# A change to a kernel

A Trainium2 kernel in raw Bass for eight cores. Each change is traced through the code before it is run; then its result is given, and at the end why.

## The inputs

From the reference program:

~~~python
D_MODEL = 1024
BATCH = 16
SEQ = 2048
DEPTH = 2
CHUNK = 64
D_PLE = 256
EPS = 1e-6
A_HEADS = 8
A_HEAD_DIM = 64
A_WIDTH = A_HEADS * A_HEAD_DIM
A_LEFT_CHUNKS = 8
A_BAND = (A_LEFT_CHUNKS + 1) * CHUNK
REL_MAX = 128
B_HEADS = 4
B_NOPE = 128
B_ROPE = 64
B_VDIM = 128
B_WIDTH = B_HEADS * B_VDIM
Q_LORA = 256
KV_LORA = 128
ROPE_THETA = 10000.0
Q_BLOCK = 128
MAX_POS_OFFSET = 4096
D_MIX = A_WIDTH + B_WIDTH
IN_SIZES = (A_WIDTH, A_WIDTH, A_WIDTH, A_WIDTH, Q_LORA, KV_LORA, B_ROPE, B_WIDTH)
D_IN = 4 * A_WIDTH + Q_LORA + KV_LORA + B_ROPE + B_WIDTH
kernel_name = "hybrid_chunked_relpos_mla_trunk"
def setup_inputs(seed: int = 0) -> dict:
    key = jax.random.key(seed)
    ks = jax.random.split(key, 20)
    f32 = jnp.float32
    nrm = lambda k, shape, fan_in: jax.random.normal(k, shape, f32) * (fan_in ** -0.5)
    gain = lambda k, shape: 1.0 + 0.05 * jax.random.normal(k, shape, f32)
    x = jax.random.normal(ks[0], (BATCH, SEQ, D_MODEL), f32)
    p = jax.random.normal(ks[1], (DEPTH, BATCH, SEQ, D_PLE), f32)
    offs = jax.random.randint(ks[2], (BATCH, 1), 0, MAX_POS_OFFSET, dtype=jnp.int32)
    positions = (jnp.arange(SEQ, dtype=jnp.int32)[None, :] + offs).astype(jnp.int32)
    return {
        "x": x,
        "p": p,
        "positions": positions,
        "norm_mix": gain(ks[3], (DEPTH, D_MODEL)),
        "w_in": nrm(ks[4], (DEPTH, D_MODEL, D_IN), D_MODEL),
        "rel_bias": 0.5 * jax.random.normal(ks[5], (DEPTH, A_HEADS, 2 * REL_MAX + 1), f32),
        "g_q": gain(ks[6], (DEPTH, Q_LORA)),
        "w_uq": nrm(ks[7], (DEPTH, Q_LORA, B_HEADS * (B_NOPE + B_ROPE)), Q_LORA),
        "g_kv": gain(ks[8], (DEPTH, KV_LORA)),
        "w_ukv": nrm(ks[9], (DEPTH, KV_LORA, B_HEADS * (B_NOPE + B_VDIM)), KV_LORA),
        "w_out": nrm(ks[10], (DEPTH, D_MIX, D_MODEL), D_MIX),
        "norm_ple": gain(ks[11], (DEPTH, D_MODEL)),
        "w_pe": nrm(ks[12], (DEPTH, D_PLE, D_MODEL), D_PLE),
        "w_pg": nrm(ks[13], (DEPTH, D_MODEL, D_MODEL), D_MODEL),
        "b_pg": 0.02 * jax.random.normal(ks[14], (DEPTH, D_MODEL), f32),
        "norm_final": gain(ks[15], (D_MODEL,)),
    }
~~~

## The kernel

This version passes the check below. Parts that the changes do not touch are left out, as marked.

~~~python
import contextlib
import numpy as np
import concourse.bass as bass
import concourse.mybir as mybir
from concourse.bass_utils import run_bass_kernel_spmd
F32 = mybir.dt.float32
BF16 = mybir.dt.bfloat16
I32 = mybir.dt.int32
AF = mybir.ActivationFunctionType
ALU = mybir.AluOpType
NCORES = 8
SEQ = 2048
DM = 1024
NSL = 4
SL = 512
NG = 8
# ... lines 17 to 19 left out
TWO_PI_HI = 6.28125
TWO_PI_LO = 0.0019353071795864769
PI = float(np.pi)
T_QA, T_KA, T_VA, T_GA, T_CQ, T_CKV, T_KR, T_GB = 0, 4, 8, 12, 16, 18, 19, 20
NTILE = 24
W1_ORDER = (16, 18, 20, 22, 8, 10, 4, 6, 0, 2, 12, 14)
# ... lines 26 to 31 left out
class Counts:
# ... lines 33 to 36 left out
    def up(self, name, *key):
        self.value[name] = self.value.get(name, 0) + 1
        self.when[(name,) + key] = self.value[name]
        return self.handles.get(name), 1
    def landed(self, name, *key):
        self.value[name] = self.value.get(name, 0) + 16
        self.when[(name,) + key] = self.value[name]
        return self.handles.get(name), 16
    def same(self, name, key, other):
        self.when[(name,) + key] = self.when[(name,) + other]
    def at(self, name, *key):
        return name, self.when[(name,) + key] if self.handles else 1
class NoInstruction:
    def then_inc(self, sem, n):
        return self
class Stream:
# ... lines 53 to 57 left out
    def wait_ge(self, name, value):
        if self.h is None or self.passed.get(name, 0) >= value:
            return
        self.passed[name] = value
        if self.next_wait is not None and self.next_wait[0] != name:
            self.h.wait_ge(self.counts.handles[self.next_wait[0]], self.next_wait[1])
        self.next_wait = (name, value)
# ... lines 65 to 84 left out
    def tt(self, out, in0, in1, op):
        return self.place(lambda h: h.tensor_tensor(out=out, in0=in0, in1=in1, op=op))
    def ts(self, out, in0, s1, op0, s2=None, op1=None):
        if op1 is None:
            return self.place(lambda h: h.tensor_scalar(out=out, in0=in0, scalar1=s1, scalar2=None, op0=op0))
        return self.place(lambda h: h.tensor_scalar(out=out, in0=in0, scalar1=s1, scalar2=s2, op0=op0, op1=op1))
    def stt(self, out, in0, scalar, in1, op0, op1):
        return self.place(lambda h: h.scalar_tensor_tensor(out=out, in0=in0, scalar=scalar, in1=in1, op0=op0, op1=op1))
# ... lines 93 to 96 left out
    def fill(self, out, value):
        return self.place(lambda h: h.memset(out, value))
# ... lines 99 to 101 left out
    def dma(self, out, in_):
        return self.place(lambda h: h.dma_start(out=out, in_=in_))
# ... lines 104 to 120 left out
    for hh in range(8):
# ... lines 122 to 130 left out
class Pace:
# ... lines 132 to 195 left out
        elif s[0] in ("atail", "btail"):
# ... lines 197 to 207 left out
    def fill(self, attention, other, last=True):
        i = j = 0
        while i < len(attention) or (last and j < len(other)):
            if i < len(attention) and (j == len(other) or self.when(attention[i]) <= self.pe + self.SLACK):
                self.attend(attention[i])
                i += 1
            else:
                self.spend(*other[j])
                j += 1
        return other[j:]
# ... lines 218 to 220 left out
    after = [[] for _ in range(nu + 8)]
    last_a = max(k for k in range(nu) if units[k][0] == "a")
    for k, (kind, hh, j, last) in enumerate(units):
# ... lines 224 to 238 left out
def project_steps(l, n):
    def z(tile):
        act = 0.0 if tile == T_KR or T_KA <= tile < T_VA else 1.0 if l == 0 and T_CQ <= tile < T_CKV else 0.5
        return [(0.86, 0.0, [("z", l, n, tile, 0)]), (0.86, act, [("z", l, n, tile, 1)])]
# ... lines 243 to 289 stand in the diff
def wide_steps(l):
    if l == 0:
        order = [(g, n, c) for g, n in ((1, 0), (0, 2), (1, 1), (0, 3), (1, 2), (1, 3)) for c in range(8)]
        for n in range(4, NG, 2):
            order += [(0, n + i, c) for i in range(2) for c in range(8)] + [(1, n + i, c) for i in range(2) for c in range(8)]
    else:
        order = [(1, 0, c) for c in range(8)]
        for n in range(2, NG):
# ... lines 298 to 300 left out
    def put(i, *s):
        first = s[0][0] in ("gate", "out")
        later.setdefault((i, 0 if first else 1), []).extend(s)
    for i, (gated, n, c) in enumerate(order):
# ... lines 305 to 335 left out
        if c == 7:
# ... lines 337 to 344 left out
            if l == 1:
                put(i + 6, ("frow", l, n))
                for c2 in range(8):
                    put(i + 7 + c2, ("final", l, n, c2))
                    if n + 4 < NG and c2 % 2 == 1:
                        put(i + 10 + c2, ("hload", l, n + 4, c2 // 2))
    out = [("bload", 1, 0)] if l == 0 else []
    out += [("emb", l, 1)] + [("mload", l, 3)] + [("hload", l, 3, k) for k in range(4)]
    for i in sorted(later):
# ... lines 354 to 362 stand in the diff
            steps += s
        for n in range(1, NG):
            ta, tb = attention_steps(l, n - 1)
            one, two = project_steps(l, n)
            steps.append(("xload", l, n + 1) if n + 1 < NG else ("w2", l, 0))
            pace = Pace()
            pace.fill(tb, pace.fill(ta, one, False) + two)
# ... lines 370 to 374 left out
        for c in range(8):
            more = [("gsum", l, 0, 2 * c), ("gsum", l, 0, 2 * c + 1)] if c < 4 else []
# ... lines 377 to 396 left out
        kind = s[0]
# ... lines 398 to 400 left out
        elif kind in ("lsum", "absorb"):
            take(s, 0, ROUND_BANKS)
        elif kind in ("scores", "atail", "btail", "bmix", "lq", "ltr", "xsum"):
# ... lines 404 to 407 left out
        elif kind in ("xrow", "lrow"):
# ... lines 409 to 411 left out
        elif kind in ("out", "gate", "grow", "frow"):
# ... lines 413 to 421 left out
def build_program():
    nc = bass.Bass("TRN2", target_bir_lowering=False)
    def din(name, shape, dt):
        return nc.dram_tensor(name, shape, dt, kind="ExternalInput").ap()
    def dscr(name, shape, dt):
        return nc.dram_tensor(name, shape, dt, kind="Internal").ap()
    x_d = din("x", [2, NSL, 128, 8, SL], F32)
    p_d = din("p", [2, 2, NSL, 128, 2, SL], F32)
    pos_d = din("pos", [2, SEQ], I32)
# ... lines 431 to 433 left out
    w_uv_d = din("w_uv", [2, 128, 512], F32)
# ... lines 435 to 441 left out
    rope_d = dscr("ropes", [NG, 96, SL], F32)
# ... lines 443 to 446 left out
    BANK = banks(PLAN)
# ... lines 448 to 452 left out
    with top:
        PSA = top.enter_context(nc.psum_tensor("psa", [128, 8 * 512], F32))
        PS = [PSA[:, i * 512:(i + 1) * 512] for i in range(8)]
# ... lines 456 to 459 left out
        wuv = SB("wuv", [128, 512], BF16)
        HB = SB("hb", [128, 2 * 4096], BF16)
        QB = SB("qb", [128, 2 * 4096], BF16)
        SG = SB("sg", [128, 3 * 2048], BF16)
        KA = SB("ka", [128, 4096], BF16)
        QA = SB("qa", [128, 4096], BF16)
        VA = SB("va", [128, 2, 4, 520], BF16)
        CKT = SB("ckt", [128, 5, 1024], BF16)
        CKV = SB("ckvt", [128, 20, 130], BF16)
        ONA = SB("ona", [128, 2048], BF16)
        ONB = SB("onb", [128, 2048], BF16)
        MX = SB("mx", [128, 8, 512], BF16)
        PTB = SB("pt", [128, 4096], BF16)
        SC = SB("sc", [128, 8192], BF16)
        CS = SB("cs", [128, 2, 512], F32)
        XS = SB("xs", [128, 4096], BF16)
        RB = SB("rb", [128, 2, 512], F32)
        SQ = SB("sq", [128, 4, 512], BF16)
# ... lines 478 to 493 left out
        gfin, invf = par[:, 70:78], par[:, 78:79]
# ... lines 495 to 504 left out
        MXf = MX[:, :, :].rearrange("p a b -> p (a b)")
# ... lines 506 to 508 left out
        qav = QA[:, :].rearrange("p (c k t) -> p c k t", c=4, k=2)
        CQN = [ptv(6), ptv(7)]
        SQ2 = [ONB[:, i * 512:(i + 1) * 512] for i in range(4)]
        HBUF = [[2, 3, 0, 1, 0, 1, 0, 1], [2, 3, 0, 1, 2, 3, 0, 1]]
# ... lines 513 to 537 left out
        def absorb_src(l):
            if l == 0:
                return CKT[:, 3, :], CKT[:, 4, 0:512]
            return CS[:, 0, :].bitcast(BF16), CS[:, 1, 0:256].bitcast(BF16)
        def bc_last(ap2d, n):
            return bass.AP(ap2d.tensor, ap2d.offset, [list(ap2d.ap[0]), list(ap2d.ap[1]), [0, n]])
        def bc_col(ap1, n):
            return bass.AP(ap1.tensor, ap1.offset, [list(ap1.ap[0]), [0, n]])
        def spread_rows(i, k):
            return bass.AP(rows_d.tensor, rows_d[i * 8 + k * 4, 0:1].offset, [[0, 128], [1, SL]])
# ... lines 548 to 563 stand in the diff
        for s in PLAN:
            if s[0] in ("xrow", "lrow", "grow") and s not in (("xrow", 0, 0), ("lrow", 0, 0)):
                ROW[s] = (len(ROW) % 2, len(ROW) % 12)
        STAT = {}
        turn = 0
        for s in PLAN:
            if s[0] in ("lsum", "gstat") or s[:2] == ("fstat", 1) or (s[0] == "xsum" and s[:2] + (0,) not in STAT and
# ... lines 571 to 577 left out
        C = Counts()
        def tensor_program(h):
            pe = Stream(h, C)
            free = {}
# ... lines 582 to 651 left out
            for s in PLAN:
# ... lines 653 to 691 left out
                elif kind == "lsum":
# ... lines 693 to 695 left out
                    for j in range(4):
                        for i in range(2):
                            pe.wait_ge(*(C.at("dproj", l, n, "sq", i) if l > 0 else C.at("aproj", l, n, "sq", i)))
                            sq = SQ[:, i, :] if l > 0 else CQN[i]
# ... lines 700 to 880 left out
        def scalar_program(h):
# ... lines 882 to 892 left out
            def row_copy(s, m, bank):
# ... lines 894 to 897 left out
                ac.act(RWO[0:m, w, :], PS[bank][0:m, 0:128], AF.Copy).then_inc(*C.up("arow", *s))
                rows_sent[w] = (f"row{w}",) + s
            for s in PLAN:
# ... lines 901 to 907 stand in the diff
                    if l > 0:
                        ac.wait_ge(*C.at("dmul", l - 1, NG - 1, "last"))
                    ac.wait_ge(*C.at("dpar"))
# ... lines 911 to 919 left out
                    ac.wait_ge(*C.at(xstage_sem(0, n, c), "sq", 0, n, c))
# ... lines 921 to 965 left out
                elif kind == "ltr":
                    _, l, n = s
                    ac.wait_ge(*C.at("plat", *s))
                    ac.act(CKV[:, n % 5 * 4:n % 5 * 4 + 4, 0:128], PSB[BANK[s]][:, 0:512].rearrange("p (j d) -> p j d", d=128),
                           AF.Copy).then_inc(*C.up("aproj", l, n, "ckv"))
                elif kind == "lq" and s[3] % 2 == 0:
# ... lines 972 to 978 stand in the diff
                elif kind == "scores":
                    _, l, n, k = s
                    u, hh, j, _ = UNITS[n][k]
# ... lines 982 to 1017 left out
                        ac.wait_ge(*C.at("dwide", "final", 1, s[2] - 1, 7))
                    ac.wait_ge(*C.at("prow", *s))
                    ac.act(RB[:, 1, :], PS[BANK[s]], AF.Copy).then_inc(*C.up("arow", *s))
# ... lines 1021 to 1057 stand in the diff
                dv.wait_ge(*C.at("arope", i))
                dv.ts(neg, tab[:, 0:512], -1.0, ALU.mult).then_inc(*C.up("drope", i, "neg"))
            def gate(l, n, tile, bank, f):
                out = SG[:, (tile - T_GA) * 512:(tile - T_GA + 1) * 512]
                if tile >= T_GB:
                    a = (1 + n % 2) * 2048 + (tile - T_GB) * 512
                    out = SG[:, a:a + 512]
                    if n >= 2:
                        dv.wait_ge(*C.at("dmix", l, n - 2, 4 + tile - T_GB))
# ... lines 1067 to 1069 left out
                dv.stt(out, scf(f), 1.0, PS[bank], ALU.add, ALU.mult).then_inc(*C.up("dproj", l, n, tile))
            turn = 0
            for s in PLAN:
                kind = s[0]
                if kind == "begin":
                    dv.wait_ge(*C.at("gmem", "ident"))
                    dv.copy(ident_b[:], ident_f[:]).then_inc(*C.up("dpar", 0))
                    dv.wait_ge(*C.at("par", 0))
# ... lines 1078 to 1084 stand in the diff
                    _, l, g = s
                    if g == 0:
                        if l > 0:
                            dv.wait_ge(*C.at("dmul", l - 1, NG - 1, "last"))
                        dv.fill(EB[:, :, 0:128], 1.0).then_inc(*C.up("dbias", l, 0))
                    else:
                        dv.wait_ge(*C.at("dbias", l, 0))
                        dv.fill(EB[0:64, :, 64:128], 0.0).then_inc(*C.up("dbias", l, 1))
                        dv.wait_ge(*C.at("abias", l, 1, 3))
                        dv.fill(EB[64:128, :, 128:192], 0.0).then_inc(*C.up("dbias", l, 2))
                elif kind == "xsum":
                    _, n, half = s
                    k = STAT[s]
                    src = PS[BANK[s]][:, 0:4]
# ... lines 1099 to 1115 left out
                    dv.wait_ge(*C.at(xstage_sem(l, n, c), "use", l, n, c))
                    dv.stt(hbv(n % 2, c), xstage(l, n, c), gmix[:, l, c:c + 1], rb, ALU.mult, ALU.mult).then_inc(*C.up("dnorm", l, n, c))
                elif kind == "z":
# ... lines 1119 to 1130 left out
                    elif tile == T_KR:
                        if (l, n) != (0, 0):
                            dv.wait_ge(*C.at("dproj", *slab_before(l, n), "qr", 1, 1))
                        dv.wait_ge(*C.at("cs0", l, n))
                        dv.wait_ge(*C.at("pz", l, n, tile))
                        dv.tt(scf(5)[0:64, :], PS[bank][0:64, :], CS[0:64, 0, :], ALU.mult).then_inc(*C.up("dproj", l, n, "kr", 0))
                        dv.wait_ge(*C.at("cs1", l, n))
                        dv.tt(scf(6)[0:64, :], PS[bank][64:128, :], CS[64:128, 1, :], ALU.mult).then_inc(*C.up("dproj", l, n, tile))
                    elif T_KA <= tile < T_VA:
# ... lines 1140 to 1145 stand in the diff
                        if n == 0:
                            dv.wait_ge(*C.at("gmem", "qa", l))
                        dv.wait_ge(*C.at("pz", l, n, tile))
                        dv.copy(qav[64:128, tile, 1, :], PS[bank][64:128, :]).then_inc(*C.up("dproj", l, n, tile))
# ... lines 1150 to 1152 left out
                elif kind == "lsum":
                    k = STAT[s]
                    src = PS[BANK[s]]
# ... lines 1156 to 1158 left out
                elif kind == "lnorm":
                    _, l, n = s
                    r = ("lrow", l, n)
                    first = (l, n) == (0, 0)
# ... lines 1163 to 1172 left out
                elif kind == "krt":
                    _, l, n, h0 = s
                    dv.wait_ge(*C.at("dproj", l, n, T_KR))
                    dv.tt(CKT[h0:h0 + 64, n % 5, 512:1024], scf(5)[0:64, :], scf(6)[0:64, :], ALU.add).then_inc(
                        *C.up("dproj", l, n, "krt", h0))
                elif kind == "lq" and s[3] % 2 == 1:
                    _, l, n, hh = s
# ... lines 1180 to 1186 stand in the diff
                    _, l, n, pp = s
                    dv.wait_ge(*(C.at("dproj", l, n, "krt", 64) if pp == 0 else C.at("dproj", l, n, "qr", 0, 1)))
                    for k2 in range(2):
                        dv.wait_ge(*C.at("plat", *s, k2))
                        dv.tt(scf(5 + k2), PS[BANK[s + (k2,)]], CS[:, k2, :], ALU.mult).then_inc(*C.up("dproj", l, n, "turn", pp, k2))
                    dv.wait_ge(*C.at("dproj", l, n, "turn", pp, 1))
                    for k2 in range(2):
                        h0, a = k2 * 64, n % 2 * 4096 + 2048 + (2 * pp + k2) * 512
                        if n < 2:
                            dv.wait_ge(*C.at("gmem", "qb", l, n))
# ... lines 1197 to 1210 left out
                elif kind == "values":
# ... lines 1212 to 1214 left out
                    if u == "a" and last:
# ... lines 1216 to 1220 left out
                        dv.tt(ONA[:, :].rearrange("p (q d) -> p q d", d=512)[:, :, hh * 64:(hh + 1) * 64], ov[:, :, 0:64],
                              bc_last(r, 64), ALU.mult).then_inc(*C.up("dacc", l, n, "a", hh))
                    elif u == "b" and j in (4 * t + 1, 4 * t + 3):
                        g, o = (j - 4 * t) // 2, hh % 2
# ... lines 1225 to 1230 stand in the diff
                        dv.tt(ONB[:, a:a + 256].rearrange("p (q d) -> p q d", d=128), ov[:, :, 0:128], bc_last(r, 128),
                              ALU.mult).then_inc(*C.up("dacc", l, n, "b", hh, g))
                elif kind == "atail":
# ... lines 1234 to 1236 left out
                    if (l, n) == (1, 0):
                        dv.wait_ge(*C.at("dnorm", l, 0, 7))
# ... lines 1239 to 1284 left out
        def pool_program(h):
            po = Stream(h, C)
            before = [None]
            def alone():
                if before[0]:
                    po.wait_ge(*before[0])
# ... lines 1291 to 1299 left out
            def input_weights(l, tiles):
                for a in tiles:
                    if l > 0:
                        b = 2 + a // 8 if a < 16 else None
                        if b:
                            po.wait_ge(*C.at("awide", "fsq", 0, b - 2, 7))
                            for k in range(4):
                                po.wait_ge(*C.at(f"st{b}_{k}", 0, b - 2, 2 * k + 1))
# ... lines 1308 to 1313 stand in the diff
                po.dma(uk, w_uk_d[l].rearrange("p h d -> p (h d)")).then_inc(*C.landed("uk", l))
                po.dma(wqr[:, :, :], w_qr_d[l]).then_inc(*C.landed("wqr", l))
            rows_used = [None, None]
            masked = 0
            for s in PLAN:
                kind = s[0]
                if kind == "begin":
                    alone()
                    po.fill(ident_f[:], 1.0).then_inc(*C.up("gmem", "i0"))
# ... lines 1323 to 1327 left out
                    po.fill(ones_b[:], 1.0).then_inc(*C.up("gmem", "ones"))
                    before[0] = C.at("gmem", "ones")
                    alone()
                    po.fill(nhalf[:], -0.5).then_inc(*C.up("gmem", "nhalf"))
                    before[0] = C.at("gmem", "nhalf")
                    alone()
                    po.fill(RWC[:, :, :], 0.0).then_inc(*C.up("gmem", "rwc"))
                    before[0] = C.at("gmem", "rwc")
# ... lines 1336 to 1342 stand in the diff
                        r = rcs[:, STAT["xsum", 0, 0], 0:4]
                        po.wait_ge(*C.at("dstat", "xsum", 0, 1))
# ... lines 1345 to 1373 stand in the diff
                        r = rcs[:, STAT[s], :]
                        po.wait_ge(*C.at("dstat", *s))
                        alone()
                        po.tt(r, r, nhalf[:, :], ALU.pow).then_inc(*C.up("gpow", "lrow", 0, 0))
                        before[0] = C.at("gpow", "lrow", 0, 0)
                    else:
                        pow_rows(("lrow", l, n), rcs[:, STAT[s], :], ("dstat",) + s)
# ... lines 1381 to 1399 left out
                elif kind == "w2":
# ... lines 1401 to 1408 left out
                    po.dma(QB[:, 0:4096], w_pg_d[l].rearrange("p c n -> p (c n)")[:, 0:4096]).then_inc(*C.landed("wpg0", l))
                    po.dma(XS[:, :], w_pg_d[l].rearrange("p c n -> p (c n)")[:, 4096:8192]).then_inc(*C.landed("wpg1", l))
                    po.wait_ge(*C.at("dmix", l, NG - 2, 7))
                    po.dma(SG[:, 2048:4096], w_pe_d[l].rearrange("p c n -> p (c n)")).then_inc(*C.landed("wpe", l))
                elif kind == "emb":
                    _, l, n = s
                    if n >= 2:
                        po.wait_ge(*C.at("pwide", "emit", l, n - 2, 7))
                    elif n == 1:
# ... lines 1418 to 1430 stand in the diff
                        input_weights(1, W1_ORDER[k:k + 1])
                    elif k == 12:
                        latent_weights(1)
                    else:
                        po.dma(wuv[:], w_uv_d[1]).then_inc(*C.landed("wuv", 1))
                elif kind == "pads":
                    po.wait_ge(*C.at("pwide", "gate", 0, NG - 1, 7))
                    for i in range(2):
                        for hh in range(4):
                            h0, a = 64 if hh % 2 == 0 else 0, i * 4096 + 2048 + hh * 512
# ... lines 1441 to 1458 left out
        def sync_program(h):
# ... lines 1460 to 1462 left out
            def load_x(l, n, c, use):
                src = x_d[n // NSL, n % NSL, :, c, :] if l == 0 else h1_d[n, :, c, :]
# ... lines 1465 to 1467 left out
            def send_row(s, m, outs):
# ... lines 1469 to 1473 left out
                sp.dma(rows_d[i * 8:i * 8 + m, :], RWO[0:m, w, :]).then_inc(*C.landed(f"row{w}", *s))
                sp.wait_ge(*C.at(f"row{w}", *s))
                for k, out in enumerate(outs):
                    sp.dma(out, spread_rows(i, k)).then_inc(*C.landed(f"in{w}_{k}", *s))
                row_turn[i] = ((w, s), len(outs))
            for s in PLAN:
# ... lines 1480 to 1487 stand in the diff
                        d = sp.dma(t.bitcast(F32), x_d[0, 0, :, c:c + 2, :].rearrange("p c t -> p (c t)"))
                        d.then_inc(*C.landed(f"x0_{k}", "sq", 0, 0, c))
# ... lines 1490 to 1516 stand in the diff
                        *C.landed("cs1", l, n))
                elif kind == "bload":
                    _, l, g = s
                    if g > 0:
                        sp.wait_ge(*C.at("abias", l, 0, 3))
                    elif l > 0:
                        sp.wait_ge(*C.at("dmix", l - 1, NG - 1, 7))
                    sp.dma(SG[:, 4096:6144].bitcast(F32), extb_d[l].rearrange("p h c -> p (h c)")[:, g * 1024:(g + 1) * 1024]).then_inc(
                        *C.landed("ext", l, g))
                elif kind == "xload":
# ... lines 1527 to 1533 stand in the diff
                            if n == 1:
                                sp.wait_ge(*C.at("pwide", "gate", 0, NG - 1, 7))
# ... lines 1536 to 1542 stand in the diff
                    C.same(xstage_sem(0, n, c), ("use", 0, n, c), ("sq", 0, n, c))
                elif kind == "xout":
                    _, l, n, c = s
                    more = xnext(l, n, c)
                    if more is not None:
                        sp.wait_ge(*C.at("dnorm", l, n, c))
                        load_x(l, n, more, "use")
# ... lines 1550 to 1564 left out
                elif kind == "mload":
                    _, l, n = s
                    b = HBUF[l][n]
                    before = [m for m in range(n) if HBUF[l][m] == b]
# ... lines 1569 to 1577 left out
                elif kind == "hload":
                    _, l, n, k = s
                    b = HBUF[l][n]
                    before = [m for m in range(n) if HBUF[l][m] == b]
# ... lines 1582 to 1589 left out
                    if l == 0:
                        src = x_d[n // NSL, n % NSL, :, 2 * k:2 * k + 2, :]
                    else:
                        sp.wait_ge(*C.at(f"st{HBUF[0][n]}_{k}", 0, n, 2 * k + 1))
                        src = h1_d[n, :, 2 * k:2 * k + 2, :]
# ... lines 1595 to 1617 left out
        C.value = {}
# ... lines 1619 to 1637 left out
def _host_inputs(x, p, positions, norm_mix, w_in, rel_bias, g_q, w_uq, g_kv, w_ukv, w_out,
# ... lines 1639 to 1658 left out
    qi, ki = np.arange(128)[None, :], np.arange(128)[:, None]
    idx = np.stack([np.clip(qi - ki + 128 * d, -128, 128) + 128 for d in range(2)], axis=1)
    extb = c_(rb[:, :, idx].transpose(0, 2, 1, 3, 4).reshape(2, 128, 8, 256))
    invf = np.tile((np.float32(10000.0) ** (-np.arange(0, 64, 2, dtype=np.float32) / np.float32(64)))
# ... lines 1663 to 1686 left out
    return np.concatenate(outs, axis=0)
~~~

## The check

Each version is built for the chip and then run in the instruction-level simulator with its race detector on. The run must end, and the outputs must be finite and agree with the reference within bounds. A version can fail by a data race, a semaphore race, a deadlock, NaN or inf, wrong values, a read of memory that it has not written, or a refusal by the build. The simulator fills memory that was never written with NaN and refuses most reads of bytes that still belong to an earlier tile.

## Change 1, to the kernel above

~~~diff
--- before.py
+++ after.py
@@ -243,47 +243,49 @@
     absorb = [(0.25, 0.0, [("absorb", l, kc)]) for kc in range(2)]
     one = absorb + [(0.0, 0.0, [("tables", l, 0)])] if l > 0 and n == 0 else []
     one += z(T_CQ) + z(T_CQ + 1) + z(T_CKV) + z(T_GB)
-    one += [(0.3, 0.0, [("lsum", l, n)])] + z(T_GB + 1) + [(0.15, 0.2, [("lrow", l, n)])]
-    if l == 0 and n == 0:
-        one += [(0.0, 0.0, [("rope", 1), ("w0", 0), ("bload", 0, 0)])]
+    one += [(0.3, 0.0, [("lsum", l, n)])] + z(T_GB + 1) + [(0.15, 0.2, [("lrow", l, n)] + ([("fills",)] if l == 0 and n == 0 else []))]
     one += z(T_GB + 2) + z(T_GB + 3)
-    if l == 0 and n == 0:
-        one += absorb + [(0.0, 1.0, [("sin", 1)])]
-    one += z(T_KR)
+    start = l == 0 and n == 0
+    one += absorb if start else z(T_KR)
     lq = [[(0.43, 0.5 * (1 - hh % 2), [("lq", l, n, hh)])] for hh in range(4)]
     lr = [[(0.86, 0.0, [("lr", l, n, pp)])] for pp in range(2)]
     free = lambda *s: [(0.0, 0.0, list(s))]
-    two = [(1.73, 0.5, [("z", l, n, T_VA + j, 2)]) for j in range(4)]
-    two[1:1] = free(("krt", l, n, 0))
-    two[3:3] = free(("krt", l, n, 64))
-    two[4:4] = free(("lnorm", l, n))
+    krt = [free(("krt", l, n, 64 * i)) for i in range(2)]
+    va = [[(1.73, 0.5, [("z", l, n, T_VA + j, 2)])] for j in range(4)]
     k, q, g = ([z(a + c) for c in range(4)] for a in (T_KA, T_QA, T_GA))
-    two += k[0] + [(0.3, 0.5, [("ltr", l, n)])] + k[1] + lq[0] + lq[1] + k[2] + lq[2] + lq[3] + k[3] + lr[0] + q[0] + q[1] + lr[1]
-    if n < NG - 1:
-        two += free(("tables", l, n + 1))
-    if n == 0 and l == 0:
-        two += [(0.0, 1.5, [("bias", 0, 0), ("bload", 0, 1)])]
-    two += q[2] + q[3] + g[0] + g[1] + g[2] + g[3]
-    if n == 0 and l == 0:
-        two.append((0.0, 1.5, [("bias", 0, 1)]))
+    ltr = [(0.3, 0.5, [("ltr", l, n)])]
+    norm, tables = free(("lnorm", l, n)), free(("tables", l, n + 1)) if n < NG - 1 else []
+    if start:
+        two = va[0] + va[1] + norm + va[2] + va[3] + k[0] + ltr + k[1] + lq[0] + lq[1] + k[2] + lq[2] + lq[3] + z(T_KR) + krt[0] + krt[1]
+        two += k[3] + lr[0] + q[0] + q[1] + lr[1] + q[2] + q[3] + g[0] + g[1] + g[2] + g[3]
+    else:
+        two = va[0] + krt[0] + va[1] + krt[1] + norm + va[2] + va[3]
+        two += k[0] + ltr + k[1] + lq[0] + lq[1] + k[2] + lq[2] + lq[3] + k[3] + lr[0] + q[0] + q[1] + lr[1] + tables + q[2] + q[3]
+        two += g[0] + g[1] + g[2] + g[3]
     steps, cut = one + two, len(one)
     if n + 1 < NG:
         end = len(steps)
-        put = {end - 26 + c if c < 4 else end - 14 + c: (0.0, 0.0, ("xout", l, n + 1, c)) for c in range(8)}
-        first = end - 56 if n > 0 else end - 52
+        if start:
+            squares, sums, row, out = (end - 35, end - 26), (end - 30, end - 21), end - 18, (end - 13, end - 9)
+        else:
+            squares, sums, row, out = (end - 56, end - 46), (end - 50, end - 40), end - 36, (end - 26, end - 10)
+        put = {out[c // 4] + c % 4: (0.0, 0.0, ("xout", l, n + 1, c)) for c in range(8)}
         if l == 0:
-            more = {first + 6: ("xsum", n + 1, 1), first + 16: ("xsum", n + 1, 0), first + 17: ("xpow", l, n + 1),
-                    first + 20: ("xrow", l, n + 1)}
+            more = {sums[0]: ("xsum", n + 1, 1), sums[1]: ("xsum", n + 1, 0), sums[1] + 1: ("xpow", l, n + 1), row: ("xrow", l, n + 1)}
             for c in range(4):
-                more[first + c] = ("xsq", n + 1, 4 + c)
-                more[first + 10 + c] = ("xsq", n + 1, c)
+                more[squares[0] + c] = ("xsq", n + 1, 4 + c)
+                more[squares[1] + c] = ("xsq", n + 1, c)
         else:
             more = {end - 46: ("xpow", l, n + 1), end - 43: ("xrow", l, n + 1)}
-        if l == 0 and n == 0:
-            more[first + 5] = ("w0", 1)
-            more[first + 15] = ("w0", 2)
         for i, s in more.items():
             put[i] = (0.4 if s[0] == "xsum" else 0.1, 0.5 if s[0] == "xsq" else 0.2, s)
+        if start:
+            for k in range(12):
+                steps[k + 1][2].append(("rope", 0, k) if k < 11 else ("sin", 0))
+                steps[end - 32 + k][2].append(("rope", 1, k) if k < 11 else ("sin", 1))
+            steps[end - 19][2].append(("bload", 0, 0))
+            steps[end - 8][2].extend([("bias", 0, 0), ("bload", 0, 1)])
+            steps[end - 1][2].extend([("bias", 0, 1), ("ropeout", 0), ("tables", 0, 1), ("ropeout", 1)])
         for i, (pe, act, s) in put.items():
             steps[i] = (steps[i][0] + pe, steps[i][1] + act, steps[i][2] + [s])
     return steps[:cut], steps[cut:]
@@ -354,9 +356,8 @@
         out += later[i]
     return out
 def plan():
-    steps = [("begin",), ("rope", 0), ("xsq", 0, 0), ("xsq", 0, 1), ("xsq", 0, 2), ("xsq", 0, 3), ("xsum", 0, 0)]
-    steps += [("xsq", 0, 4), ("xsq", 0, 5), ("xsq", 0, 6), ("xsq", 0, 7), ("xsum", 0, 1), ("xpow", 0, 0), ("xrow", 0, 0)]
-    steps += [("xout", 0, 0, c) for c in range(8)] + [("xload", 0, 1), ("sin", 0), ("tables", 0, 0)]
+    steps = [("begin",)] + [("xsq", 0, c) for c in range(4)] + [("xsum", 0, 0)] + [("xsq", 0, c) for c in range(4, 8)]
+    steps += [("xsum", 0, 1), ("xpow", 0, 0), ("xrow", 0, 0)] + [("xout", 0, 0, c) for c in range(8)] + [("w0",)]
     for l in range(2):
         one, two = project_steps(l, 0)
         for _, _, s in one + two:
@@ -548,16 +549,20 @@
         def xstage(l, n, c):
             if l == 0 and n == 0 and c >= 4:
                 return HB[:, 4096 + (c - 4) * 1024:4096 + (c - 3) * 1024].bitcast(F32)
+            if l == 0 and n == 1 and c < 4:
+                return (ONA[:, c * 1024:(c + 1) * 1024] if c < 2 else CKT[:, c - 1, :]).bitcast(F32)
             if l == 1 and n == 0:
                 return MXf[:, 1024 + c % 3 * 1024:2048 + c % 3 * 1024].bitcast(F32)
             return xsf(c % 4)
         def xstage_sem(l, n, c):
             if l == 0 and n == 0:
                 return f"x0_{c // 2}"
+            if l == 0 and n == 1:
+                return f"x1_{c}"
             return f"xm{c % 3}" if l == 1 and n == 0 else f"xs{c % 4}"
         def xnext(l, n, c):
             if l == 0:
-                return c + 4 if n > 0 and c < 4 else None
+                return c + 4 if n > 1 and c < 4 else None
             k = 3 if n == 0 else 4
             return c + k if c + k < 8 else None
         ROW = {}
@@ -901,7 +906,7 @@
                 kind = s[0]
                 if kind == "sin":
                     tab = ONB[:, :] if s[1] == 0 else QB[:, 4096:6144]
-                    ac.wait_ge(*C.at("drope", s[1], "ang"))
+                    ac.wait_ge(*C.at("drope", s[1], 10))
                     ac.act(tab.bitcast(F32), MXf[:, 1024:3072].bitcast(F32), AF.Sin).then_inc(*C.up("arope", s[1]))
                 elif kind == "bias":
                     _, l, g = s
@@ -972,7 +977,7 @@
                     _, l, n, hh = s
                     if (l, n) == (0, 1):
                         for k in range(4):
-                            ac.wait_ge(*C.at(f"rope{k}", 1, 2))
+                            ac.wait_ge(*C.at(f"rope1_{k}", 2))
                     ac.wait_ge(*C.at("plat", *s))
                     a = n % 2 * 4096 + hh * 512
                     ac.act(QB[:, a:a + 512], PS[BANK[s]], AF.Copy).then_inc(*C.up("aproj", l, n, "qb", hh))
@@ -1021,37 +1026,35 @@
         def vector_program(h):
             dv = Stream(h, C)
             rows_landed = {}
-            def rope_tables(i):
+            def rope_angle(i, k):
                 pos = (MXf[:, 0:1024] if i == 0 else PTB[:, 1024:2048]).bitcast(I32)
                 ang = MXf[:, 1024:3072].bitcast(F32)
                 ki, kf = PTB[:, 0:1024].bitcast(I32), PTB[:, 0:1024].bitcast(F32)
                 a0, a1 = ang[:, 0:512], ang[:, 512:1024]
-                if i == 0:
-                    dv.wait_ge(*C.at("dpar"))
+                if k > 0:
+                    dv.wait_ge(*C.at("drope", i, k - 1))
+                if k == 0:
+                    dv.wait_ge(*(C.at("dpar") if i == 0 else C.at("arope", 0)))
+                    dv.wait_ge(*C.at(f"pos{i}", i))
+                    dv.ts(a0, pos, invf[:, 0:1], ALU.mult).then_inc(*C.up("drope", i, k))
+                elif k == 1:
+                    dv.ts(ki, a0, float(1 / (2 * np.pi)), ALU.mult).then_inc(*C.up("drope", i, k))
+                elif k == 2:
+                    dv.stt(a0, ki, -TWO_PI_HI, a0, ALU.mult, ALU.add).then_inc(*C.up("drope", i, k))
+                elif k == 3:
+                    dv.stt(a0, ki, -TWO_PI_LO, a0, ALU.mult, ALU.add).then_inc(*C.up("drope", i, k))
+                elif k == 4:
+                    dv.ts(kf, a0, PI, ALU.is_gt, -2 * PI, ALU.mult).then_inc(*C.up("drope", i, k))
+                elif k == 6:
+                    dv.ts(kf, a0, -PI, ALU.is_lt, 2 * PI, ALU.mult).then_inc(*C.up("drope", i, k))
+                elif k == 8:
+                    dv.ts(a1, a0, PI / 2, ALU.add).then_inc(*C.up("drope", i, k))
+                elif k == 9:
+                    dv.ts(kf, a1, PI, ALU.is_gt, -2 * PI, ALU.mult).then_inc(*C.up("drope", i, k))
+                elif k == 10:
+                    dv.tt(a1, a1, kf, ALU.add).then_inc(*C.up("drope", i, k))
                 else:
-                    dv.wait_ge(*C.at("arope", 0))
-                dv.wait_ge(*C.at(f"pos{i}", i))
-                dv.ts(a0, pos, invf[:, 0:1], ALU.mult).then_inc(*C.up("drope", i, 0))
-                dv.wait_ge(*C.at("drope", i, 0))
-                dv.ts(ki, a0, float(1 / (2 * np.pi)), ALU.mult).then_inc(*C.up("drope", i, 1))
-                dv.wait_ge(*C.at("drope", i, 1))
-                dv.stt(a0, ki, -TWO_PI_HI, a0, ALU.mult, ALU.add).then_inc(*C.up("drope", i, 2))
-                dv.wait_ge(*C.at("drope", i, 2))
-                dv.stt(a0, ki, -TWO_PI_LO, a0, ALU.mult, ALU.add).then_inc(*C.up("drope", i, 3))
-                dv.wait_ge(*C.at("drope", i, 3))
-                dv.ts(kf, a0, PI, ALU.is_gt, -2 * PI, ALU.mult).then_inc(*C.up("drope", i, 4))
-                dv.wait_ge(*C.at("drope", i, 4))
-                dv.tt(a0, a0, kf, ALU.add).then_inc(*C.up("drope", i, 5))
-                dv.wait_ge(*C.at("drope", i, 5))
-                dv.ts(kf, a0, -PI, ALU.is_lt, 2 * PI, ALU.mult).then_inc(*C.up("drope", i, 6))
-                dv.wait_ge(*C.at("drope", i, 6))
-                dv.tt(a0, a0, kf, ALU.add).then_inc(*C.up("drope", i, 7))
-                dv.wait_ge(*C.at("drope", i, 7))
-                dv.ts(a1, a0, PI / 2, ALU.add).then_inc(*C.up("drope", i, 8))
-                dv.wait_ge(*C.at("drope", i, 8))
-                dv.ts(kf, a1, PI, ALU.is_gt, -2 * PI, ALU.mult).then_inc(*C.up("drope", i, 9))
-                dv.wait_ge(*C.at("drope", i, 9))
-                dv.tt(a1, a1, kf, ALU.add).then_inc(*C.up("drope", i, "ang"))
+                    dv.tt(a0, a0, kf, ALU.add).then_inc(*C.up("drope", i, k))
             def rope_neg(i):
                 neg = (MXf[:, 3072:4096] if i == 0 else KA[:, 2048:3072]).bitcast(F32)
                 tab = (ONB[:, :] if i == 0 else QB[:, 4096:6144]).bitcast(F32)
@@ -1078,7 +1081,7 @@
                     dv.ts(hbpg, hbpg, 0.5, ALU.mult).then_inc(*C.up("dpar", 1))
                     dv.ts(cneg, cneg, -1.0, ALU.mult).then_inc(*C.up("dpar"))
                 elif kind == "rope":
-                    rope_tables(s[1])
+                    rope_angle(s[1], s[2])
                 elif kind == "sin":
                     rope_neg(s[1])
                 elif kind == "bias":
@@ -1140,6 +1143,9 @@
                         a = n % 2 * 2048 + (tile - T_KA) * 512
                         if n == 0:
                             dv.wait_ge(*C.at("gmem", "qa", l))
+                        if (l, n) == (0, 1):
+                            for k in range(4):
+                                dv.wait_ge(*C.at(f"rope1_{k}", 2))
                         dv.wait_ge(*C.at("pz", l, n, tile))
                         dv.copy(KA[:, a:a + 512], PS[bank]).then_inc(*C.up("dproj", l, n, tile))
                     elif tile < T_KA:
@@ -1180,7 +1186,7 @@
                     a = n % 2 * 4096 + hh * 512
                     if (l, n) == (0, 1):
                         for k in range(4):
-                            dv.wait_ge(*C.at(f"rope{k}", 1, 2))
+                            dv.wait_ge(*C.at(f"rope1_{k}", 2))
                     dv.wait_ge(*C.at("plat", *s))
                     dv.copy(QB[:, a:a + 512], PS[BANK[s]]).then_inc(*C.up("dproj", l, n, "qb", hh))
                 elif kind == "lr":
@@ -1225,6 +1231,9 @@
                         ov = PS[ACC_B[g]][:, 0:258].rearrange("p (q d) -> p q d", d=129)
                         r = rcp[:, 2 + hh % 2, g * 2:(g + 1) * 2]
                         a = o * 512 + g * 256
+                        if (l, n) == (0, 0):
+                            for i in range(4):
+                                dv.wait_ge(*C.at(f"rope0_{i}", 2))
                         dv.wait_ge(*C.at("ppv", l, n, k))
                         dv.recip(r, ov[:, :, 128]).then_inc(*C.up("dacc", l, n, "rb", hh, g))
                         dv.wait_ge(*C.at("dacc", l, n, "rb", hh, g))
@@ -1308,6 +1317,9 @@
                         else:
                             po.wait_ge(*C.at("pwide", "out", 0, 1, 7))
                     po.dma(W1[:, a:a + 2, :], w_in_d[l, :, a:a + 2, :]).then_inc(*C.landed("w1_%d" % (a // 2), l))
+            def second_slab(c):
+                po.dma(xstage(0, 1, c), x_d[0, 1, :, c, :]).then_inc(*C.landed(xstage_sem(0, 1, c), "sq", 0, 1, c))
+                C.same(xstage_sem(0, 1, c), ("use", 0, 1, c), ("sq", 0, 1, c))
             def latent_weights(l):
                 uq, uk = absorb_src(l)
                 po.dma(uq, w_qn_d[l].rearrange("p h d -> p (h d)")).then_inc(*C.landed("uq", l))
@@ -1336,7 +1348,16 @@
                     po.wait_ge(*C.at("x0_1", "sq", 0, 0, 2))
                     input_weights(0, W1_ORDER[:4])
                     latent_weights(0)
-                    input_weights(0, W1_ORDER[4:6])
+                    input_weights(0, W1_ORDER[4:8])
+                elif kind == "w0":
+                    for c in range(4, 8):
+                        po.wait_ge(*C.at("dnorm", 0, 0, c - 4))
+                        second_slab(c)
+                    input_weights(0, W1_ORDER[8:10])
+                    for c in range(4):
+                        second_slab(c)
+                    input_weights(0, W1_ORDER[10:12])
+                    po.dma(wuv[:], w_uv_d[0]).then_inc(*C.landed("wuv", 0))
                 elif kind == "xpow":
                     _, l, n = s
                     if (l, n) == (0, 0):
@@ -1345,29 +1366,30 @@
                         alone()
                         po.tt(r, r, nhalf[:, 0:4], ALU.pow).then_inc(*C.up("gpow", "xrow", 0, 0))
                         before[0] = C.at("gpow", "xrow", 0, 0)
-                        alone()
-                        po.fill(qav[64:128, :, 0, :], 0.0).then_inc(*C.up("gmem", "qa0", 0))
-                        before[0] = C.at("gmem", "qa0", 0)
-                        alone()
-                        po.fill(qav[0:64, :, 1, :], 0.0).then_inc(*C.up("gmem", "qa", 0))
-                        before[0] = C.at("gmem", "qa", 0)
-                        for i in range(2):
-                            for hh in range(4):
-                                h0, a = 64 if hh % 2 == 0 else 0, i * 4096 + 2048 + hh * 512
-                                alone()
-                                po.fill(QB[h0:h0 + 64, a:a + 512], 0.0).then_inc(*C.up("gmem", "qb", 0, i))
-                                before[0] = C.at("gmem", "qb", 0, i)
-                        for i in range(2):
-                            alone()
-                            po.fill(VA[:, i, :, :], 1.0).then_inc(*C.up("gmem", "va", 0))
-                            before[0] = C.at("gmem", "va", 0)
-                        alone()
-                        po.fill(CKV[:, :, 128:130], 1.0).then_inc(*C.up("gmem", "ckv"))
-                        before[0] = C.at("gmem", "ckv")
                     elif l == 0:
                         pow_rows(("xrow", l, n), rcs[:, STAT["xsum", n, 0], 0:4], ("dstat", "xsum", n, 0))
                     else:
                         pow_rows(("xrow", l, n), rs1[:, n, :], ("dstat", "fstat", 0, n))
+                elif kind == "fills":
+                    for i in range(2):
+                        alone()
+                        po.fill(VA[:, i, :, :], 1.0).then_inc(*C.up("gmem", "va", 0))
+                        before[0] = C.at("gmem", "va", 0)
+                    alone()
+                    po.fill(qav[64:128, :, 0, :], 0.0).then_inc(*C.up("gmem", "qa0", 0))
+                    before[0] = C.at("gmem", "qa0", 0)
+                    alone()
+                    po.fill(qav[0:64, :, 1, :], 0.0).then_inc(*C.up("gmem", "qa", 0))
+                    before[0] = C.at("gmem", "qa", 0)
+                    for i in range(2):
+                        for hh in range(4):
+                            h0, a = 64 if hh % 2 == 0 else 0, i * 4096 + 2048 + hh * 512
+                            alone()
+                            po.fill(QB[h0:h0 + 64, a:a + 512], 0.0).then_inc(*C.up("gmem", "qb", 0, i))
+                            before[0] = C.at("gmem", "qb", 0, i)
+                    alone()
+                    po.fill(CKV[:, :, 128:130], 1.0).then_inc(*C.up("gmem", "ckv"))
+                    before[0] = C.at("gmem", "ckv")
                 elif kind == "lsum":
                     _, l, n = s
                     if (l, n) == (0, 0):
@@ -1418,13 +1440,6 @@
                         for c in range(2):
                             po.wait_ge(*C.at(f"mx{c}", l, NG - 1))
                     po.dma(ptin(n % 2), p_d[l, n // NSL, n % NSL]).then_inc(*C.landed(f"pt{n % 2}", l, n))
-                elif kind == "w0":
-                    k = s[1]
-                    if k > 0:
-                        po.wait_ge(*C.at("xs3", "sq", 0, 1, 7 if k == 1 else 3))
-                    input_weights(0, W1_ORDER[6 + 2 * k:8 + 2 * k])
-                    if k == 2:
-                        po.dma(wuv[:], w_uv_d[0]).then_inc(*C.landed("wuv", 0))
                 elif kind == "w1":
                     k = s[1]
                     if k < 12:
@@ -1480,8 +1495,6 @@
                 kind = s[0]
                 if kind == "begin":
                     sp.dma(par[:], par_d).then_inc(*C.landed("par", 0))
-                    sp.dma(MXf[:, 0:1024].bitcast(I32),
-                           bass.AP(pos_d.tensor, pos_d[0, 0:1].offset, [[SL, 4], [0, 32], [1, SL]])).then_inc(*C.landed("pos0", 0))
                     for k in range(4):
                         c = 2 * k
                         t = XS[:, c * 1024:(c + 2) * 1024] if k < 2 else HB[:, 4096 + (c - 4) * 1024:4096 + (c - 2) * 1024]
@@ -1490,27 +1503,33 @@
                         C.same(f"x0_{k}", ("sq", 0, 0, c + 1), ("sq", 0, 0, c))
                         for c in (2 * k, 2 * k + 1):
                             C.same(f"x0_{k}", ("use", 0, 0, c), ("sq", 0, 0, 2 * k))
+                    sp.dma(MXf[:, 0:1024].bitcast(I32),
+                           bass.AP(pos_d.tensor, pos_d[0, 0:1].offset, [[SL, 4], [0, 32], [1, SL]])).then_inc(*C.landed("pos0", 0))
                     sp.dma(PTB[:, 1024:2048].bitcast(I32),
                            bass.AP(pos_d.tensor, pos_d[1, 0:1].offset, [[SL, 4], [0, 32], [1, SL]])).then_inc(*C.landed("pos1", 1))
-                elif kind == "sin":
+                elif kind == "sin" and s[1] == 0:
+                    sp.wait_ge(*C.at("drope", 0, "neg"))
+                    tab, neg = ONB[0:32, :].bitcast(F32), MXf[0:32, 3072:4096].bitcast(F32)
+                    for q in range(4):
+                        sp.dma(CS[q * 32:(q + 1) * 32, 0, :], tab[:, 512:1024]).then_inc(*C.landed("cs0", 0, 0))
+                    for q in range(4):
+                        sp.dma(CS[q * 32:(q + 1) * 32, 1, :], neg if q % 2 == 0 else tab[:, 0:512]).then_inc(*C.landed("cs1", 0, 0))
+                elif kind == "ropeout":
                     i = s[1]
                     tab = (ONB[:, :] if i == 0 else QB[:, 4096:6144]).bitcast(F32)
                     neg = (MXf[:, 3072:4096] if i == 0 else KA[:, 2048:3072]).bitcast(F32)
-                    if i > 0:
-                        for k in range(4):
-                            sp.wait_ge(*C.at(f"rope{k}", 0, 2))
                     sp.wait_ge(*C.at("drope", i, "neg"))
                     for k in range(4):
                         p = slice(k * 32, (k + 1) * 32)
                         for r, src in ((0, tab[p, 512:1024]), (1, neg[p, :]), (2, tab[p, 0:512])):
-                            sp.dma(rope_d[i * 4 + k, r * 32:(r + 1) * 32, :], src).then_inc(*C.landed(f"rope{k}", i, r))
+                            sp.dma(rope_d[i * 4 + k, r * 32:(r + 1) * 32, :], src).then_inc(*C.landed(f"rope{i}_{k}", r))
                 elif kind == "tables":
                     _, l, n = s
                     if n > 0:
                         sp.wait_ge(*C.at("dproj", l, n - 1, "turn", 1, 1))
                     elif l > 0:
                         sp.wait_ge(*C.at("plat", "absorb", 1, 1))
-                    sp.wait_ge(*C.at(f"rope{n % 4}", n // 4, 2))
+                    sp.wait_ge(*C.at(f"rope{n // 4}_{n % 4}", 2))
                     sp.dma(CS[:, 0, :], bass.AP(rope_d.tensor, rope_d[n, 0:1, 0:1].offset, [[0, 4], [SL, 32], [1, SL]])).then_inc(
                         *C.landed("cs0", l, n))
                     sp.dma(CS[:, 1, :], bass.AP(rope_d.tensor, rope_d[n, 32:33, 0:1].offset, [[0, 2], [SL, 64], [1, SL]])).then_inc(
@@ -1527,7 +1546,7 @@
                     _, l, n = s
                     if l == 0:
                         for c in range(4, 8):
-                            sp.wait_ge(*C.at("dnorm", 0, n - 1, c if n > 1 else c - 4))
+                            sp.wait_ge(*C.at("dnorm", 0, n - 1, c))
                             load_x(0, n, c, "sq")
                     else:
                         for c in range(3 if n == 0 else 4):
@@ -1536,7 +1555,7 @@
                             elif n > 1:
                                 sp.wait_ge(*C.at("dnorm", 1, n - 1, c + 4))
                             load_x(1, n, c, "use")
-                elif kind == "xsq" and s[1] > 0 and s[2] >= 4:
+                elif kind == "xsq" and s[1] > 1 and s[2] >= 4:
                     n, c = s[1], s[2] - 4
                     sp.wait_ge(*C.at("asq", n, 1, c))
                     load_x(0, n, c, "sq")
~~~

### Trace

1. Hunks, in order.
   - `project_steps`: slab (0,0) gets its own order. T_KR and `krt` move late, `rope` is split into 11 steps, and `fills` and `ropeout` are new.
   - `plan`: rope, sin, tables and `xload 0 1` leave the start; `("w0",)` is added.
   - `xstage`, `xstage_sem`, `xnext`: slab 1 stages c 0..3 in ONA and CKT 1, 2, under semaphores `x1_c`.
   - ACT: `sin` waits on `drope` key 10, and `lq` on `rope1_k`.
   - DVE: `rope_angle`, and waits before KA, QB and ONB writes.
   - Pool: `second_slab`, `w0`, `fills`.
   - SP: pos0 goes later, `sin 0` fills CS directly, `ropeout` writes rope_d, and the `xload` and `xsq` conditions change.

2. Step indices for (0,0).
   - `one`: four z pairs 0-7, `lsum` 8, GB+1 9-10, `lrow`+`fills` 11, GB+2 and GB+3 12-15, absorb 16-17.
   - `two`: va 18, 19, `lnorm` 20, va 21-22, k0 23-24, `ltr` 25, k1 26-27, `lq` 28-29, k2 30-31, `lq` 32-33, T_KR 34-35, `krt` 36-37, k3 38-39, `lr` 40, q0 and q1 41-44, `lr` 45, q2 and q3 46-49, g 50-57; `end` is 58.
   - Rope 0 k=0..10 sit on 1..11 and `sin 0` on 12. Rope 1 sits on 26..36 and `sin 1` on 37.
   - Squares are at 23-26 and 32-35, sums at 28 and 37, `xpow` 38, `xrow` 40, `xout` 45-52. The order square, sum, pow, row, out holds. Could `append` mutate a shared list? Each z, free and absorb list is fresh in the call, and `put` rebuilds tuples only afterwards.

3. For other slabs, the old inserts at 1, 3 and 4 gave va0, krt0, va1, krt1, lnorm, va2, va3. The new `else` writes exactly that, with `tables` still after lr1. The offsets end-56, end-50, end-46, end-40, end-36 equal the old first+0, +6, +10, +16, +20. Unchanged.

4. Rope arithmetic. k = 5 and 7 reach `else`, a0 += kf; 10 adds kf to a1. Each k waits `drope` k-1, which covers same-engine read after write; the Trainium skill warns that the Vector drain does not. Rope 1 k=0 waits `arope 0`, so the shared angles in MXf 1024:3072 are rewritten only after ACT has read them. ki uses PTB 0:1024 and pos1 uses 1024:2048, both before attention fills PTB in slab 1. CQN is `ptv(6)`, `ptv(7)`; `ptv` is not printed.

5. CS for slab 0. Four DMAs raise `cs0` to 64 and four raise `cs1` to 64, and the last key keeps 64.
   - T_KR waits both full values, so partial completions of DMAs sharing the semaphore cannot satisfy it, which is the danger the Trainium skill states.
   - Contents: the old pattern read cos rows 0-31 four times and rows 32-95 (neg, sin) twice. The new code copies `tab[:, 512:1024]` to four quadrants, then neg, sin, neg, sin. Partitions 0:32 of the tables are slab 0. Equal.
   - SP waits `drope 0 neg`, which itself follows `arope`, so the table is written.

6. Is CS overwritten early by `tables 0 1`? It sits at step 57 and waits `turn 1 1`, the last `lr` read; T_KR was read earlier on DVE. It also waits `rope0_1` at 48, reached because `ropeout 0` stands before it in the same list. Later n = 2, 3 use `rope0_n`, and 4..7 use `rope1_(n-4)`, issued right after. Separate names also make the dropped wait before the second table's DMAs unnecessary.

7. Table 0 now stays in ONB and MXf 3072:4096 until step 57. Who overwrites them?
   - ONB is written by `dacc b` at (0,0), which gained waits for all four `rope0_i` at 48, every one of the three DMAs per semaphore. The direct CS reads are covered by DVE's own `cs0`/`cs1` waits at T_KR.
   - MX 6 and 7 are B mixes, signalled by `dmix` and formed from ONB after those waits.
   - SQ2 also aliases ONB. Its ACT users are left out; no printed line writes it for slab 1. That remains the main uncertainty.

8. Table 1: QB 4096:6144 and KA 2048:3072.
   - Slab 1 `lq` writes on ACT and DVE wait `rope1_k` 48. The KA copies at (0,1) gain the same wait; T_KA tile 4 gives column 2048, right on neg 1.
   - Pool's QB fills start at 2048 and 6144, clear of the table.
   - Does SP block? `ropeout 1` waits `drope 1 neg` from step 37, long issued. No cycle.

9. Slab 1 staging. c=0, 1 take ONA 0:1024 and 1024:2048; c=2, 3 take CKT 1 and 2; absorb's weights occupy CKT 3 and 4.
   - Each is 1024 bf16, or 512 fp32, matching the DMA source.
   - c 4..7 reuse XS c-4 after `dnorm 0 0 c-4`; ACT's squares of that data precede the row that `dnorm` needs.
   - ONA is next written by slab 0 attention on DVE, after its own `dnorm 0 1` and behind its wait on the `dacc` count of the reciprocal, which DVE issues after `dnorm 0 1`. CKT 1's `krt` is likewise DVE, behind its wait on `dproj T_KR`, which DVE issues after `dnorm`.
   - Each `x1_c` carries one 16, and "use" copies the "sq" key. `xnext` returns None for n=1, and SP's `xsq` loader now needs n > 1, so nothing loads twice. `xload 0 2` waits `dnorm 0 1 c` for c 4..7, the readers of those XS slots. Good.

10. Does Pool's wait in `w0` stall something it must feed? It waits `dnorm 0 0 0..3`, which needs `xpow 0 0`, earlier on Pool. The `lsum` power comes later, and nothing before those norms needs it. W1 tiles 4:8 issue at begin and 8:12 in `w0`; for l = 0 `input_weights` has no waits and PE waits on `w1_*`. wuv follows.

11. `fills` after `lrow`, VA first. `gmem` is one counter in Pool order, each fill behind `alone()`, and the keys are recomputed, so reordering keeps them consistent. T_VA at 18, T_KA at 24 and `lr` follow in plan order; printed consumers wait on `qa` and `qb`. A late fill delays them but cannot be skipped.

12. Late T_KR. scf(5), scf(6) are written at 35 and read by `krt` behind `dproj T_KR`; `lr` pp 0 waits `krt 64` before reusing them. For (0,0) there is no earlier `qr` to wait for. PSUM bank turns come from `banks(PLAN)`, recomputed for the new order.

13. Bias: `bload 0 0` at 39, `bias 0 0` and `bload 0 1` at 50, `bias 0 1` at 57. SP's wait on `abias 0 0 3` needs the first load and `dpar`, so rows issued earlier are unaffected. SG 4096:6144 is next the gate region of slab 1, whose remaining waits are in the left-out lines after the `dmix` wait.

14. Twelve more semaphore names appear (eight `x1`, four rope); the total cannot be formed. The riskiest new access is the table held in ONB until step 57, closed by `dv.wait_ge(*C.at(f"rope0_{i}", 2))`; the KA copy wait closes its twin. No printed line leaves a fault open, so the forecast is a pass, with left-out SQ2 users and the semaphore total as residual risk.

Verdict before the run: it passes the check (chance of passing: 80 in 100).

### Result

The version passed the check. It also gave the right result on a Trainium2 chip.

## Why change 1 passed

A near version failed with a data race:

~~~text
RaceCondition: Single-core race (core 0)
WRITE(sb_onb) without proper synchronization with prior op READ(sb_onb) that updates s_rope0_0 to 48, but this WRITE only waited on s_rope0_0 >= 0. The prior op is SDMA packets on HWDGE queue of SP (qSPDynamicHW) engines 0,1,2,3,4,5,6,7,8,9,10,11,12,13,14,15 (#21 on engine 0).
Prior Instruction I-21516 :  SP DMACopy out=[dt.float32@ropes_set+32768:[[512, 32], [1, 512]]] in=[dt.float32@sb_onb_set:[[1024, 32], [1, 512]]] queue=qSPDynamicHW mode=Copy oob_is_err=True cce_op=AluOpType.bypass single_packet=False ant_dge_precooked=True  update:S[s_rope0_0]+=16
[cut]
~~~

From that version to this one:

~~~diff
--- before.py
+++ after.py
@@ -1232,4 +1232,7 @@
                         r = rcp[:, 2 + hh % 2, g * 2:(g + 1) * 2]
                         a = o * 512 + g * 256
+                        if (l, n) == (0, 0):
+                            for i in range(4):
+                                dv.wait_ge(*C.at(f"rope0_{i}", 2))
                         dv.wait_ge(*C.at("ppv", l, n, k))
                         dv.recip(r, ov[:, :, 128]).then_inc(*C.up("dacc", l, n, "rb", hh, g))
~~~

The change keeps rope table 0 in ONB while `("ropeout", 0)` moves to the last step of slab (0,0). Two of SP's three DMAs per quadrant then read `tab` (ONB) late, the third reads `neg` (MXf), and the next printed writer of ONB is DVE's `dacc ... "b"` multiply for slab 0. The two run on different queues, so only a semaphore orders them.

The line that keeps it right is `dv.wait_ge(*C.at(f"rope0_{i}", 2))` for four `i`, placed under `if (l, n) == (0, 0):` before that write. `landed` adds 16 per DMA, so key 2 is 48, the full count of all three.

The near version lacks exactly these three lines. Its message names a write to `sb_onb` against an SP DMA that reads `sb_onb`, writes `ropes`, and takes `s_rope0_0` to 48, with the write having waited on `>= 0`. The writing instruction is cut; the `dacc` multiply is the likely one, since the waits stand in front of it and remove the report. The rule comes from the message, and the Trainium skill's DMA page agrees: only the full count means the data has moved. The other table copy, in QB and KA, is guarded likewise by the `rope1_{k}` waits.

The trace in hindsight. The forecast was right. Step 7 decided it: it named ONB, the `dacc b` write and the waits at 48.

Step 2's "58" and its positions recount correctly, and so do the 64s of step 5. Step 10 says "W1 tiles 4:8 issue at begin"; these are positions 4 to 7 of `W1_ORDER`, the tile pairs that start at 8, 10, 4 and 6, and its "8:12" are likewise positions, the pairs that start at 0, 2, 12 and 14. Step 13's "`bias 0 0` and `bload 0 1` at 50" is right: end - 8.

Steps 7 (SQ2), 11 and 13 rested partly on left-out lines, and step 4 on the unprinted `ptv`. The result settles the open doubts of step 14: the SQ2 users of ONB raise no race, and the added semaphore names fit.

To carry over. When a change delays a DMA that reads an on-chip buffer, find the buffer's next writer on every engine and check that it waits for the full count of that DMA, itself or through a chain of waits, here 48 for three DMAs on one semaphore.
